# A change to a kernel

A Trainium2 kernel in Tile. Each change is traced through the code before it is run; then its result is given, and at the end why.

## The inputs

From the reference program:

~~~python
D_MODEL = 1024
BATCH = 1
SEQ = 512
DEPTH = 1
N_Q_HEADS = 8
N_KV_HEADS = 2
GROUP = N_Q_HEADS // N_KV_HEADS
HEAD_DIM = 64
ROT_DIM = HEAD_DIM // 4
ROPE_THETA = 500000.0
WINDOW = 128
ATTN_BLOCK = 128
ATTN_WIDTH = N_Q_HEADS * HEAD_DIM
KV_WIDTH = N_KV_HEADS * HEAD_DIM
HGRN_HEADS = 4
HGRN_KEY_DIM = 128
HGRN_VAL_DIM = 128
HGRN_KEY_WIDTH = HGRN_HEADS * HGRN_KEY_DIM
HGRN_WIDTH = HGRN_HEADS * HGRN_VAL_DIM
HGRN_CHUNK = 64
IN_SIZES = (ATTN_WIDTH, KV_WIDTH, KV_WIDTH,
            HGRN_KEY_WIDTH, HGRN_KEY_WIDTH, HGRN_WIDTH, HGRN_WIDTH,
            D_MODEL, D_MODEL)
IN_WIDTH = sum(IN_SIZES)
N_GROUPS = 4
EXPERTS_PER_GROUP = 8
N_EXPERTS = N_GROUPS * EXPERTS_PER_GROUP
TOP_K = 2
EXPERT_FF = 512
MOE_BLOCK = 128
NORM_EPS = 1e-6
CHUNK = 64
N_LEFT_CHUNKS = 8
BAND = (N_LEFT_CHUNKS + 1) * CHUNK
D_MIX = D_MODEL
D_ATTN = D_MIX // 2
N_HEADS = D_ATTN // HEAD_DIM
D_POOL = D_MIX - D_ATTN
POOL_WINDOWS = (2, 4, 8, 16)
N_POOL_GROUPS = len(POOL_WINDOWS)
def setup_inputs(seed=0):
    out = dict(first_inputs(seed))
    for name, value in second_inputs(seed + 1).items():
        if name != "x":
            out[name + "_2"] = value
    return out
def setup_inputs(seed=0):
    import zlib
    import numpy as np
    out = dict(_drawn_inputs(seed))
    spreads = {}
    factors = {'q_norm_w': 4.597,
     'k_norm_w': 7.335,
     'attn_sinks': 63.709,
     'hgrn_norm_w': 2.784,
     'b_router_group': 3.224,
     'q_norm_2': 7.971,
     'k_norm_2': 7.968}
    for name, (base, spread) in spreads.items():
        noise = np.random.default_rng([zlib.crc32(name.encode()), seed]).standard_normal(out[name].shape)
        drawn = base * np.exp(spread * noise) if base else spread * noise
        out[name] = __import__('jax').numpy.asarray(drawn.astype(out[name].dtype))
    for name, factor in factors.items():
        out[name] = (out[name] * factor).astype(out[name].dtype)
    return out
~~~

## The kernel

This version passes the check below. Parts that the changes do not touch are left out, as marked.

~~~python
from collections import deque
from contextlib import ExitStack
import concourse.bass as bass
import concourse.tile as tile
from concourse import mybir
from concourse._compat import with_exitstack
F32 = mybir.dt.float32
F32R = mybir.dt.float32r
I32 = mybir.dt.int32
U32 = mybir.dt.uint32
AF = mybir.ActivationFunctionType
ALU = mybir.AluOpType
# ... lines 13 to 16 left out
NT = 4
EPS = 1e-6
NEXP = 32
# ... lines 20 to 26 left out
N1, N2, F1, MX, F2, LB, HG, PSC, Q1, K1, Q2, K2, NROW = 0, 8, 16, 24, 32, 40, 48, 49, 53, 54, 55, 56, 57
def f32v(ap):
    return ap.bitcast(F32)
class Load:
    def __init__(self, tag, shape, emit, after=None):
        self.tag, self.shape, self.emit, self.after = tag, shape, emit, after
# ... lines 33 to 39 left out
class K:
# ... lines 41 to 49 left out
        self.bgs = []
        self.npr = {}
    def nm(self, s):
        self.uid += 1
        return f"{s}_{self.uid}"
    def bank(self, i):
        return self.psp.tile([128, 512], F32, tag=f"b{i}", bufs=1, name=self.nm("bank"))
    def ring(self, ids):
        st = {"n": -1}
        def nxt():
            st["n"] += 1
            return self.bank(ids[st["n"] % len(ids)])
        return nxt
    def reg(self, tag, shape, dt, pool=None):
        return (pool or (self.top if tag[0] == "M" else self.base)).tile(shape, dt, tag=tag, name=self.nm(tag))
    def split(self, hi, lo, src, pool=False):
        nc = self.nc
        nc.scalar.copy(out=hi, in_=src)
        (nc.gpsimd if pool else nc.vector).tensor_tensor(out=lo, in0=src, in1=f32v(hi), op=ALU.subtract)
    def newton(self, pool, ms, n, tag, out):
        V = self.nc.vector
# ... lines 71 to 73 left out
        V.tensor_scalar(out=w.bitcast(I32), in0=ms.bitcast(I32), scalar1=1, scalar2=None, op0=ALU.logical_shift_right)
        V.tensor_scalar(out=h, in0=ms, scalar1=-0.5, scalar2=None, op0=ALU.mult)
        yield
        V.tensor_scalar(out=y.bitcast(I32), in0=w.bitcast(I32), scalar1=-1, scalar2=0x5F3759DF,
                        op0=ALU.mult, op1=ALU.add)
        yield
        for _ in range(3):
# ... lines 81 to 96 left out
        while self.loads and self.loads[0].tag not in self.busy:
# ... lines 98 to 101 left out
    def load(self, tag, shape, emit, after=None):
# ... lines 103 to 105 left out
    def free(self, *tags):
        for t in tags:
            self.busy.discard(t)
        self.pump()
    def fill(self):
        self.pump()
        while self.items and sum("mm" in r[0] for r in self.ready) < 4:
            it = self.items[0]
            if "call" in it:
                self.ready.append((self.items.popleft(), None))
                continue
            ld = it["load"]
            if ld.tile is None:
                break
            self.items.popleft()
            raw = it["ap"](ld.tile)
            dims = raw.shape[1:]
            sl = self.sp[:, self.nslot % 4, :, :]
            self.nslot += 1
            hi, lo = sl[:, 0, :], sl[:, 1, :]
            if len(dims) > 1:
                names = "abc"[: len(dims)]
                pat = "p (" + " ".join(names) + ") -> p " + " ".join(names)
                kw = {c: d for c, d in zip(names, dims)}
                hi, lo = hi.rearrange(pat, **kw), lo.rearrange(pat, **kw)
            self.split(hi, lo, raw, pool=it.get("pool", False) and self.nslot % 3 > 0)
            ld.uses -= 1
            if ld.uses == 0:
                self.busy.discard(ld.tag)
                if ld.after:
                    ld.after()
                self.pump()
            self.ready.append((it, sl))
# ... lines 139 to 145 left out
    def advance(self):
        for b in list(self.bgs):
            if next(b, "end") == "end":
                self.bgs.remove(b)
    def until(self, cond):
        n = 0
        while not cond():
            n += 1
            assert n < 2000, "no progress"
            self.advance()
# ... lines 156 to 172 left out
    def ftile(self, load, apfn, act, post, bank, nk=8, guard=None, cols=slice(0, 512), st=None):
        nc = self.nc
        st = {} if st is None else st
# ... lines 176 to 192 left out
    def tok(self, load, apfn, act, tiles, ks, st, post, banks, first=True, last=True, guard=None, W=512):
# ... lines 194 to 233 left out
    def square(self, t, dh):
        self.nc.scalar.activation(out=self.junk, in_=self.x[:, t, 512 * dh:512 * dh + 512], func=AF.Square,
                                  accum_out=self.ss[:, t, dh:dh + 1])
    def rstd_ops(self, y, t):
        V = self.nc.vector
        c = self.base.tile([128, 3], F32, tag=f"nr{t % 2}", name=self.nm("nr"), bufs=2)
        m, w, h = (c[:, i:i + 1] for i in range(3))
        V.tensor_scalar(out=m, in0=self.ss[:, t, 0:1], scalar1=self.ss[:, t, 1:2], scalar2=D * EPS, op0=ALU.add,
                        op1=ALU.add)
        yield
        V.tensor_scalar(out=w.bitcast(I32), in0=m.bitcast(I32), scalar1=1, scalar2=None, op0=ALU.logical_shift_right)
        V.tensor_scalar(out=h, in0=m, scalar1=-0.5 / D, scalar2=None, op0=ALU.mult)
        yield
        V.tensor_scalar(out=y.bitcast(I32), in0=w.bitcast(I32), scalar1=-1, scalar2=0x5F3759DF + (5 << 23),
                        op0=ALU.mult, op1=ALU.add)
        yield
        for _ in range(3):
# ... lines 251 to 254 left out
    def rstd(self, p, *also):
        y = self.base.tile([128, 2], F32, tag="ms", name=self.nm("ms"), bufs=2)
        self.weave(*[self.rstd_ops(y[:, i:i + 1], 2 * p + i) for i in range(2)], *also)
        return y
    def norm(self, p, src, wc, act, banks, key, wait=None, also=()):
        nc, V = self.nc, self.nc.vector
        bank = self.ring(banks[:2])
        self.npr[(key, p)] = 0
        while (wait is not None and not wait()) or (p and self.npr[(key, 0)] < 8):
            yield
        vs = {}
        def turn(kk):
            v = vs[kk] = bank().rearrange("p (a b) -> p a b", a=2)
            for a in range(2):
                k = 2 * kk + a
                for i in range(2):
                    nc.tensor.transpose(v[:, a, 128 * i:128 * i + 128], src(2 * p + i)[:, 128 * k:128 * k + 128],
                                        self.ident)
# ... lines 273 to 275 left out
        for _ in range(3):
            yield
        ps = self.bank(banks[2])
# ... lines 279 to 282 left out
        nc.scalar.copy(out=rb, in_=ps[:, 0:256])
        for kk in range(5):
# ... lines 285 to 297 left out
    def nguard(self, key, p, n=4):
        return lambda g: self.npr.get((key, p), 0) >= min(8, n * g + n)
    def setup(self):
        nc, tc, ctx, a = self.nc, self.tc, self.ctx, self.a
        V = nc.vector
        ctx.enter_context(tc.manual_schedule())
        self.psp = ctx.enter_context(tc.tile_pool(name="psp", bufs=1, space=PSUM))
        b = self.base = ctx.enter_context(tc.tile_pool(name="base", bufs=1))
        self.cp = b.tile([128, P_N], F32, name="cp")
        self.par = b.tile([128, NROW], F32, name="par")
# ... lines 308 to 313 left out
        self.ident = self.cp[:, P_ID:P_ID + 128]
# ... lines 315 to 322 left out
        self.NT = self.reg("NT", [128, 2048], F32)
# ... lines 324 to 331 left out
        nc, V = self.nc, self.nc.vector
        ps = self.bank(5)
        nc.tensor.transpose(ps[:, 0:NROW], self.rows, self.ident[0:NROW, 0:NROW])
        nc.scalar.copy(out=self.par, in_=ps[:, 0:NROW])
    def params2(self):
        nc, V, par = self.nc, self.nc.vector, self.par
# ... lines 338 to 341 left out
        V.tensor_tensor(out=d[:, 0:2], in0=par[:, Q1:Q1 + 2], in1=m.to_broadcast([128, 2]), op=ALU.mult)
        yield
        V.tensor_tensor(out=d[:, 0:2], in0=d[:, 0:2], in1=mc.to_broadcast([128, 2]), op=ALU.add)
        yield
        V.tensor_scalar(out=d[:, 0:1], in0=d[:, 0:1], scalar1=0.125, scalar2=None, op0=ALU.mult)
        yield
        V.tensor_scalar(out=d[:, 2:3], in0=par[:, HG:HG + 1], scalar1=0.5, scalar2=None, op0=ALU.mult)
        yield
        V.tensor_scalar(out=d[:, 3:4], in0=par[:, Q2:Q2 + 1], scalar1=0.125, scalar2=None, op0=ALU.mult)
        yield
        V.tensor_tensor(out=lm, in0=par[:, LB:LB + 4], in1=par[:, LB + 4:LB + 8], op=ALU.max)
        yield
        V.tensor_tensor(out=l0, in0=par[:, LB:LB + 4], in1=lm, op=ALU.subtract)
        yield
        V.tensor_tensor(out=l1, in0=par[:, LB + 4:LB + 8], in1=lm, op=ALU.subtract)
# ... lines 357 to 359 left out
        V.tensor_tensor(out=lm, in0=l0, in1=l1, op=ALU.add)
# ... lines 361 to 363 left out
        V.tensor_tensor(out=lm, in0=l0, in1=lm, op=ALU.mult)
        yield
        V.tensor_scalar(out=l1, in0=lm, scalar1=-0.5, scalar2=0.5, op0=ALU.mult, op1=ALU.add)
        yield
        V.tensor_tensor(out=l0, in0=lm, in1=l1, op=ALU.add)
        yield
    def phase_a(self):
        nc, tc, a = self.nc, self.tc, self.a
        V = nc.vector
# ... lines 373 to 375 left out
        self.sp = self.reg("R5", [128, 4, 2, 512], F32R)
# ... lines 377 to 436 left out
        def tables():
            an, kk = ang[:, 0], ang[:, 1]
# ... lines 439 to 481 left out
        def weights():
# ... lines 483 to 500 left out
        def prep():
            bank = self.ring((2, 3))
            for p in range(2):
                while ev["q"] < 2 * p + 2:
                    yield
                st = pool.tile([128, 2, 10], F32, tag="pst", name=self.nm("pst"), bufs=2)
# ... lines 507 to 517 left out
                tt = slice(2 * p, 2 * p + 2)
# ... lines 519 to 530 left out
                r4 = pool.tile([128, 4, 2, 10, 8], F32, tag="sc", name=self.nm("r4"), bufs=2)
# ... lines 532 to 538 left out
                for jj in range(3):
# ... lines 540 to 545 left out
                    if jj < 2:
                        nc.scalar.mul(out=qT[:, 2 * jj:2 * jj + 2, 256 * p:256 * p + 256], in_=ps,
                                      mul=self.dcol[:, 0:1])
# ... lines 549 to 553 left out
        def attention():
# ... lines 555 to 592 left out
            def turn(i):
                P = hs.pop(i)[0]
                pt = pts[i] = pool.tile([128, 7, 128], F32, tag="pt", name=self.nm("pt"), bufs=2)
                ps = tbank()
                for n in range(4):
                    nc.tensor.transpose(ps[:, n * 128:(n + 1) * 128], P[:, n, 128:256], self.ident)
                nc.scalar.copy(out=pt[:, 0:4, :].rearrange("p a b -> p (a b)"), in_=ps)
                ps = tbank()
                for n in range(1, 4):
                    nc.tensor.transpose(ps[:, (n - 1) * 128:n * 128], P[:, n, 0:128], self.ident)
                V.tensor_copy(pt[:, 4:7, :].rearrange("p a b -> p (a b)"), ps[:, 0:384])
# ... lines 604 to 617 left out
        A = pool.tile([128, 4, 128], F32, name="at")
# ... lines 619 to 644 left out
        def hgrn():
            bank = self.ring((6, 7))
# ... lines 647 to 754 left out
        for p in range(2):
            st, tt = {}, (2 * p, 2 * p + 1)
            self.feed(self.tok(lkv, lambda t, k: t[:, k:k + 2, :], act, tt, list(range(8)), st, kv_post, (0, 1),
                               guard=lambda k, p=p: self.npr.get(("a", p), 0) > k, W=256))
            st = {}
# ... lines 760 to 793 left out
        for _ in range(4):
# ... lines 795 to 808 left out
        def tail():
# ... lines 810 to 814 left out
            self.top = tc.alloc_tile_pool(name="top", bufs=1, reuse_waits="tile")
# ... lines 816 to 827 left out
    def branch2(self, act, lzb, lbh, lwo, ma, zb):
        nc, V, tp = self.nc, self.nc.vector, self.top
# ... lines 830 to 852 left out
        def post(dh):
            def fn(t, ps):
                xv = self.x[:, t, 512 * dh:512 * dh + 512]
# ... lines 856 to 859 left out
        self.xdone = {}
# ... lines 861 to 866 left out
        V, tp = self.nc.vector, self.top
# ... lines 868 to 878 left out
    def router(self):
        nc, tp = self.nc, self.top
        V = nc.vector
# ... lines 882 to 885 left out
        for p in range(2):
            bank = self.ring((0, 1))
            tt = slice(2 * p, 2 * p + 2)
            hT2 = tp.tile([128, 2, 8, 128], F32, tag="xT4", name=self.nm("hnT"))
            lgb = None
            for dh in range(2):
                while self.xdone.get((p, dh), 0) < 2:
                    yield
                late = p and dh
                half = slice(512 * dh, 512 * dh + 512)
# ... lines 896 to 903 left out
                if dh:
                    y = self.rstd(p)
                for i in range(2):
                    t = 2 * p + i
                    self.split(self.hn[0][:, t, half], self.hn[1][:, t, half], self.x[:, t, half], pool=late)
                if not late:
                    yield
                    yield
                if p:
                    lgb = lgb or [self.bank(2)[:, 0:36], self.bank(3)[:, 0:36]]
                elif dh:
                    b2 = self.bank(2)
# ... lines 916 to 923 left out
            V.tensor_copy(self.r2[:, tt, 0], y)
            V.tensor_tensor(out=self.r2[:, tt, 1], in0=y, in1=f32v(self.r2[:, tt, 0]), op=ALU.subtract)
# ... lines 926 to 939 left out
            m8, oh = m8s[:, tt], ohs[p]
# ... lines 941 to 947 left out
            V.tensor_tensor(out=ng, in0=io[:, None, 0:4].to_broadcast([128, 2, 4]),
                            in1=gi[:, :, None].to_broadcast([128, 2, 4]), op=ALU.not_equal)
            lv = LE.rearrange("p t (g j) -> p t g j", g=4)
            V.scalar_tensor_tensor(out=lv, in0=ng[:, :, :, None].to_broadcast([128, 2, 4, 8]), scalar=-1e30, in1=lv,
# ... lines 952 to 955 left out
            V.tensor_tensor(out=oh, in0=io[:, None, None, :].to_broadcast([128, 2, 2, 32]),
                            in1=ei[:, :, :, None].to_broadcast([128, 2, 2, 32]), op=ALU.is_equal)
            V.tensor_tensor(out=self.asg[:, tt, :], in0=oh[:, 0], in1=oh[:, 1], op=ALU.add)
            for _ in range(0 if p else 3):
                yield
            ps = bank()
# ... lines 962 to 968 left out
            V.scalar_tensor_tensor(out=self.pos[:, tt, :].rearrange("p t e -> p (t e)"), in0=ps[:, 0:64], scalar=1.0,
                                   in1=self.asg[:, tt, :].rearrange("p t e -> p (t e)"), op0=ALU.add, op1=ALU.mult)
            self.quad(0, slice(2 * p, 2 * p + 2))
# ... lines 972 to 977 left out
        nm, u2, sg, se, w2 = w12[:, 0], w12[:, 1], w12[:, 2], w12[:, 3], w12[:, 4:6]
        ex = tp.tile([128, NT, 8], F32, tag="LE", name=self.nm("ex"))
        V.tensor_scalar(out=nm, in0=m8s[:, :, 0, 0], scalar1=-1.0, scalar2=None, op0=ALU.mult)
        V.tensor_scalar(out=u2, in0=m8s[:, :, 1, 0], scalar1=-1.0, scalar2=None, op0=ALU.mult)
# ... lines 982 to 988 left out
        V.tensor_tensor(out=w2.rearrange("p c t -> p t c"), in0=ex[:, :, 0:2],
                        in1=se[:, :, None].to_broadcast([128, NT, 2]), op=ALU.mult)
        V.tensor_tensor(out=u2, in0=w2[:, 0, :], in1=w2[:, 1, :], op=ALU.add)
        V.reciprocal(u2, u2)
        V.tensor_tensor(out=u2, in0=u2, in1=sg, op=ALU.mult)
        V.tensor_tensor(out=w2, in0=w2, in1=u2[:, None, :].to_broadcast([128, 2, NT]), op=ALU.mult)
        for p in range(2):
            tt, oh = slice(2 * p, 2 * p + 2), ohs[p]
            V.tensor_tensor(out=oh, in0=oh, in1=w2[:, :, tt, None].to_broadcast([128, 2, 2, 32]), op=ALU.mult)
            V.tensor_tensor(out=self.wt[:, tt, :], in0=oh[:, 0], in1=oh[:, 1], op=ALU.add)
        m1 = self.m1 = self.reg("M1", [128, 3584], F32R)
        self.wt2 = m1[:, 3072:3584].rearrange("p (t q c) -> p t q c", t=NT, c=8)
        wv, w4 = self.wt.rearrange("p t (q c) -> p t q c", c=2), self.wt2
        V.tensor_copy(w4[:, :, :, 6:8], self.cp[:, P_TOK:P_TOK + 4, None, None].to_broadcast([128, NT, 16, 2]))
        V.tensor_copy(w4[:, :, :, 0:2], wv)
        V.tensor_tensor(out=w4[:, :, :, 2:4], in0=wv, in1=f32v(w4[:, :, :, 0:2]), op=ALU.subtract)
        V.tensor_copy(w4[:, :, :, 4:6], f32v(self.r2)[:, :, None, :].to_broadcast([128, NT, 16, 2]))
    def counts(self):
        nc, V = self.nc, self.nc.vector
        ps = self.sm4()
        for m in range(NT):
            nc.tensor.matmul(ps[:, 0:32], self.one, self.asg[:, m, :], start=(m == 0), stop=(m == NT - 1))
        self.cnt = self.top.tile([128, NEXP + 1], I32, name="cnt")
# ... lines 1012 to 1025 stand in the diff
            t = self.slot[tag][:, 2048 * sub:2048 * sub + 2048].rearrange("p (k c) -> p k c", k=4)
            src = self.a[("w_gate_experts", "w_up_experts", "w_down_experts")[kind]][e, half]
            self.nc.sync.dma_start(t.rearrange("p k c -> p (k c)"), src)
            self.xw[i] = t
            self.nload += 1
    def quad(self, q, ns):
        V = self.nc.vector
        n = ns.stop - ns.start
        V.tensor_tensor(out=self.oh[:, ns, :].rearrange("p t (e c) -> p t e c", e=4),
                        in0=self.iota1[:, None, None, :].to_broadcast([128, n, 4, 64]),
                        in1=self.pos[:, ns, 4 * q:4 * q + 4, None].to_broadcast([128, n, 4, 64]), op=ALU.is_equal)
    def gather(self, q, kks=(0, 1, 2, 3), half=None):
        nc, V = self.nc, self.nc.vector
        ns = (0, 1, 2, 3) if half is None else (2 * half, 2 * half + 1)
        if not half and kks[0] == 0:
            self.xT = self.top.tile([128, 8, 256], F32, tag="xT4", name=self.nm("xT"))
        xT = self.xT
        for kk in kks:
            ps = self.sm4()
            for a in range(2):
                k = 2 * kk + a
# ... lines 1047 to 1050 left out
            for a in range(2):
                k = 2 * kk + a
                v = ps[:, 256 * a:256 * a + 256]
                w = self.par[:, N2 + k:N2 + k + 1]
                if half == 1:
                    V.scalar_tensor_tensor(out=xT[:, k, :], in0=v, scalar=w, in1=xT[:, k, :], op0=ALU.mult, op1=ALU.add)
                elif a or half == 0:
                    nc.scalar.mul(out=xT[:, k, :], in_=v, mul=w)
                else:
                    V.tensor_scalar(out=xT[:, k, :], in0=v, scalar1=w, scalar2=None, op0=ALU.mult)
    def moe(self, finish):
        nc, tp = self.nc, self.top
        V = nc.vector
        NS = len(self.SLOTS)
        m1 = self.m1
        OHT = [m1[:, 512 * i:512 * i + 512] for i in range(2)]
        yh, yl = m1[:, 1024:2048], m1[:, 2048:3072]
        acc, pr = self.ring((0, 1, 2, 3)), self.ring((4, 5, 6, 7))
        self.sm4 = pr
        last = NEXP // 2 - 1
        def proj(xT, i, between=None):
            ps = acc()
            for j in (0, 2):
                if between and j:
                    between()
                for k in range(2 * j, 2 * j + 4):
                    for e in range(2):
                        nc.tensor.matmul(ps[64 * e:64 * e + 64, :], xT[:, k, 64 * e:64 * e + 64],
# ... lines 1079 to 1081 left out
        def products(p, n, d, bank):
            ps = bank()
            o = OHT[p % 2][:, 128 * n:128 * n + 128]
            nc.tensor.matmul(ps, o, yh[:, 512 * d:512 * d + 512], start=True, stop=False)
            nc.tensor.matmul(ps, o, yl[:, 512 * d:512 * d + 512], start=False, stop=True)
            return ps
        def add(n, d, ps):
            xv = self.x[:, n, 512 * d:512 * d + 512]
            V.tensor_tensor(out=xv, in0=xv, in1=ps, op=ALU.add)
        def combine(p, ds):
            for d in ds:
                for n in range(4):
                    add(n, d, products(p, n, d, pr))
        def rows():
            wq = tp.tile([128, 2, 2], F32, tag="ws", name=self.nm("ws"), bufs=2)
            at = tp.tile([128, 2, 4], F32, tag="at4", name=self.nm("at4"), bufs=2)
# ... lines 1098 to 1106 left out
            for i in range(2):
                r = slice(64 * i, 64 * i + 64)
                V.tensor_tensor(out=wq[r, 0, :], in0=w4[r, :, i], in1=w4[r, :, 2 + i], op=ALU.add)
            V.tensor_tensor(out=wq[:, 0, :], in0=wq[:, 0, :], in1=wq[:, 1, :], op=ALU.mult)
            V.tensor_tensor(out=at, in0=w4[:, :, 6:7].to_broadcast([128, 2, 4]),
                            in1=self.cp[:, None, P_OFF:P_OFF + 4].to_broadcast([128, 2, 4]), op=ALU.subtract)
            return wq, at
        def places(at):
            for i in range(2):
                V.tensor_tensor(out=OHT[i].rearrange("p (n t) -> p n t", n=4),
                                in0=self.cp[:, None, P_IOTA:P_IOTA + 128].to_broadcast([128, 4, 128]),
                                in1=at[:, i, :, None].to_broadcast([128, 4, 128]), op=ALU.is_equal)
        self.rq = 0
        tail = self.ring((4, 5, 6, 7, 2))
        for p in range(last + 1):
            q, odd = divmod(p, 2)
# ... lines 1123 to 1128 stand in the diff
                wq, at = rows()
# ... lines 1130 to 1139 stand in the diff
                combine(p - 1, (0,))
            ps = acc()
            for k in range(4):
                nc.tensor.transpose(ps[:, 128 * k:128 * k + 128], sg[:, 128 * k:128 * k + 128], self.ident)
            nc.scalar.copy(out=sg, in_=ps)
            hT = sg.rearrange("p (k s) -> p k s", k=4)
            if odd and p < last:
                combine(p - 1, (0,))
            for d in range(2):
                if d and p < last:
                    if p:
                        combine(p - 1, (1,))
                    if odd:
                        self.gather(q + 1, (1, 2, 3))
                        nxt = rows()
                ps = acc()
                for k in range(4):
# ... lines 1157 to 1162 stand in the diff
                self.expert_loads(12 * p + 10 + 2 * d + NS)
                self.split(yh[:, 512 * d:512 * d + 512], yl[:, 512 * d:512 * d + 512], ps)
            if not odd:
# ... lines 1166 to 1190 stand in the diff
        acc, sm = self.ring((1, 2, 3)), self.ring((4, 5, 6, 7))
        def block(e, off):
            pe = tp.tile([128, 2, 4], F32, tag="ope", name=self.nm("ope"))
            we = tp.tile([128, 4, 2], F32, tag="owe", name=self.nm("owe"))
            V.tensor_copy(pe[:, 0, :, None], self.pos[:, :, bass.ds(e, 1)])
            V.tensor_copy(we[:, :, 0:1], self.wt[:, :, bass.ds(e, 1)])
            V.tensor_tensor(out=we[:, :, 1:2], in0=f32v(self.r2[:, :, 0:1]), in1=f32v(self.r2[:, :, 1:2]), op=ALU.add)
# ... lines 1198 to 1209 stand in the diff
                ps = sm()
                for j in range(4):
                    k = 4 * h + j
                    v = ps[:, 128 * j:128 * j + 128]
                    for n in range(4):
# ... lines 1215 to 1217 left out
                    V.tensor_scalar(out=xT[:, k, :], in0=v, scalar1=self.par[:, N2 + k:N2 + k + 1], scalar2=None,
# ... lines 1219 to 1223 left out
            V.tensor_copy(ws, ps[:, 0:2])
            V.tensor_tensor(out=ws[:, 0:1], in0=ws[:, 0:1], in1=ws[:, 1:2], op=ALU.mult)
            ps = sm()
            for n in range(4):
                nc.tensor.transpose(ps[:, 128 * n:128 * n + 128], f32v(oh[:, n, :]), self.ident)
# ... lines 1229 to 1239 stand in the diff
            ps = sm()
            for k in range(4):
                nc.tensor.transpose(ps[:, 128 * k:128 * k + 128], sg[:, 128 * k:128 * k + 128], self.ident)
            V.tensor_copy(sg, ps)
            hT = sg.rearrange("p (k s) -> p k s", k=4)
            for d in range(2):
                nc.sync.dma_start(wd.rearrange("p k c -> p (k c)"), a[names[2]][bass.ds(e, 1), d].rearrange(
# ... lines 1247 to 1250 left out
                self.split(yh[:, 512 * d:512 * d + 512], yl[:, 512 * d:512 * d + 512], ps)
            for n in range(4):
                for d in range(2):
                    ps = acc()
                    o = oht[:, 128 * n:128 * n + 128]
                    nc.tensor.matmul(ps, o, yh[:, 512 * d:512 * d + 512], start=True, stop=False)
                    nc.tensor.matmul(ps, o, yl[:, 512 * d:512 * d + 512], start=False, stop=True)
                    xv = self.x[:, n, 512 * d:512 * d + 512]
                    V.tensor_tensor(out=xv, in0=xv, in1=ps, op=ALU.add)
        top = nc.values_load(self.cnt[0:1, NEXP:NEXP + 1], min_val=0, max_val=S)
        with tc.If(top > CAP):
            with tc.For_i(0, NEXP, 1) as e:
                c = nc.values_load(self.cnt[0:1, bass.ds(e, 1)], min_val=0, max_val=S)
# ... lines 1264 to 1266 left out
    def ffn_plan(self, pre, raws, key, then):
        nc, a, tc = self.nc, self.a, self.tc
        V = nc.vector
# ... lines 1270 to 1284 left out
        halves = ((0, 12), (12, 10))
        gl, dls = {}, {}
        for f0, n in halves:
            for f2 in range(f0 // 2, (f0 + n) // 2):
                gl[f2] = gul(f2)
# ... lines 1290 to 1299 stand in the diff
            def fn(ps):
                t = sgs.pop(f)
                V.tensor_tensor(out=t, in0=t, in1=ps, op=ALU.mult)
                hs[f] = self.fp.tile([128, 2, S], F32R, tag="h", name=self.nm("h"), bufs=14)
                self.split(hs[f][:, 0, :], hs[f][:, 1, :], t)
            return fn
# ... lines 1306 to 1312 stand in the diff
        sts = [{} for _ in range(4)]
        for p in range(2):
            items = [gu(f, i, sts[2 * f + i], slice(256 * p, 256 * p + 256), self.nguard(key, p), post=(p == 1))
                     for f in range(2) for i in range(2)]
            for g in range(2):
                self.feed([it[g] for it in items])
# ... lines 1319 to 1325 stand in the diff
            return fn
        class H:
            def __init__(s, q):
                s.q = q
            def __getitem__(s, ix):
                return hs[ix[1]][:, s.q, ix[2]]
        ha = (H(0), H(1))
        for f0, n in halves:
            for f in range(max(2, f0), f0 + n):
                self.feed(gu(f, 0) + gu(f, 1))
# ... lines 1336 to 1338 left out
            for dh in range(2):
                for tiles, banks in ((((0, 1, 2, 3), (4, 5, 6, 7) if dh else (0, 1, 2, 3)),) if not (fin and dh) else
                                     (((0, 1), (4, 5)), ((2, 3), (6, 7)))):
                    st = {}
                    for b in range(2):
                        k0 = f0 + b * n // 2
                        self.feed(self.tok(dls[(f0, dh, b)], lambda t, k, k0=k0: t[:, k - k0, :], ha, tiles,
                                           list(range(k0, k0 + n // 2)), st, dpost(dh, fin), banks,
                                           first=(b == 0), last=(b == 1)))
# ... lines 1348 to 1353 left out
    def mixer_plan(self, then):
        nc, a, tc = self.nc, self.a, self.tc
        V = nc.vector
        w_in = a["w_in_2"][0].rearrange("(k p) c -> p k c", p=128)
        act = (Ref(), Ref())
        def sec(tag, s, after=None):
            return self.load(tag, [128, 8, 512],
                             lambda t: nc.sync.dma_start(t, w_in[:, :, 512 * s:512 * s + 512]), after=after)
        def half(tag, h):
# ... lines 1363 to 1367 left out
        def products():
            for r, t in zip(cat, ("R3", "R4")):
                r.t = self.reg(t, [128, 8, 512], F32R)
            self.busy.update(("R3", "R4"))
        cat = (Ref(), Ref())
        lqk = [half("R7", 0)]
        lv = sec("R3", 2, after=products)
        lqk.append(half("R6", 1))
        lu = sec("R7", 3)
        wo = a["w_out_2"][0].rearrange("(k p) c -> p k c", p=128)
        lo = [self.load(("R6", "R7")[dh], [128, 8, 512], lambda t, dh=dh: nc.sync.dma_start(
# ... lines 1379 to 1382 left out
        def tb():
            turnb["n"] += 1
            return self.bank(turnb["ids"][turnb["n"] % len(turnb["ids"])])
        def start():
            pool = self.mp = tc.alloc_tile_pool(name="mx", bufs=1, reuse_waits="tile")
# ... lines 1388 to 1393 left out
            nc.sync.dma_start(far, bass.AP(tensor=ext.tensor, offset=ext.offset, ap=[[0, 128], [383, 8]]))
            m["T"] = pool.tile([128, 8, 256], F32, name="relT")
            hk = m["hk"] = pool.tile([128, 8, 256], F32, name="hk", tag="qT")
            nc.sync.dma_start(hk, bass.AP(tensor=ext.tensor, offset=ext.offset, ap=[[1, 128], [383, 8], [1, 256]]))
            m["kT"] = pool.tile([128, 4, S], F32, name="kT2")
            self.busy.add("R4")
            self.bgs += [pooling(), attention(), prep(), bias()]
        self.call(start)
        def bias():
            bank = self.ring((7,))
            while done["n"].get(("k", 0), 0) < 2:
                yield
            for i in range(4):
                ps = bank()
                nc.tensor.matmul(ps, m["cb"][:, B_FLIP:B_FLIP + 128],
                                 m["hk"][:, 2 * i:2 * i + 2, :].rearrange("p a b -> p (a b)"), start=True, stop=True)
                nc.scalar.copy(out=m["T"][:, 2 * i:2 * i + 2, :].rearrange("p a b -> p (a b)"), in_=ps)
# ... lines 1411 to 1415 left out
        TAG = {("q", 0): "ta", ("k", 0): "tb", ("v", 0): "tc", ("v", 1): "td",
               ("u", 0): "ta", ("u", 1): "tb"}
        def keep(nme, h=None):
            def post(t, ps):
                key = (nme, t // 2 if h is None else h)
                if key in (("q", 1), ("k", 1)):
                    c0 = 1024 * (nme == "k")
                    m[key] = self.NT[:, c0:c0 + 1024].rearrange("p (t c) -> p t c", t=4)
                elif key not in m:
                    m[key] = self.mp.tile([128, 2, 512] if h is None else [128, NT, 256], F32, tag=TAG[key],
                                          name=self.nm(nme))
                nc.scalar.copy(out=m[key][:, t % 2 if h is None else t, :], in_=ps)
                done["n"][key] = done["n"].get(key, 0) + 1
# ... lines 1429 to 1431 left out
        def prep():
            cols = (self.dcol[:, 3:4], self.par[:, K2:K2 + 1])
            bank = self.ring((6, 7))
            for h in range(2):
                for p in range(2):
# ... lines 1437 to 1439 left out
                    st = self.mp.tile([128, 2, 8], F32, tag="pst", name=self.nm("pst"), bufs=2)
# ... lines 1441 to 1458 left out
                    for i in range(2):
# ... lines 1460 to 1464 left out
                        nc.scalar.mul(out=m[("qT", "kT")[i]][:, 2 * h:2 * h + 2, 256 * p:256 * p + 256], in_=ps,
                                      mul=cols[i])
# ... lines 1467 to 1469 left out
        def attention():
# ... lines 1471 to 1518 left out
            def turn(i, part):
                if not part:
                    pts[i] = pool.tile([128, 1280], F32, tag="pt", name=self.nm("pt"), bufs=2)
                P, pt = hd[i][0], pts[i]
                for grp, o0, w in ([([(1, 1), (2, 1), (3, 1), (3, 3)], 512, 512), ([(2, 2), (3, 2)], 1024, 256)],
                                   [([(0, 0), (1, 0), (2, 0), (3, 0)], 0, 512)])[part]:
                    ps = tb()
                    for z, (n, kb) in enumerate(grp):
                        nc.tensor.transpose(ps[:, 128 * z:128 * z + 128],
                                            P[:, OFF[n] + 128 * kb:OFF[n] + 128 * kb + 128], self.ident)
                    (V.tensor_copy if o0 == 512 else nc.scalar.copy)(out=pt[:, o0:o0 + w], in_=ps[:, 0:w])
# ... lines 1530 to 1538 left out
            for i in range(8):
# ... lines 1540 to 1547 left out
                if i:
                    turn(i - 1, 0)
                yield
                exps(i, (3,))
                if i:
                    turn(i - 1, 1)
# ... lines 1554 to 1558 left out
                if i and i % 2 == 0:
                    while min(done["n"].get(("v", p), 0) for p in range(2)) < 2:
# ... lines 1561 to 1565 left out
            turn(7, 0)
            yield
            turn(7, 1)
# ... lines 1569 to 1571 left out
        def pooling():
            cb = m["cb"]
            pds = (self.spare, self.junk)
            def means(g):
# ... lines 1576 to 1587 left out
                nc.scalar.copy(out=pds[g % 2], in_=ps)
            def mapped(g):
                ps = tb()
                nc.tensor.matmul(ps, m["pw"][:, g, :], pds[g % 2], start=True, stop=True)
                sc = self.par[:, PSC + g:PSC + g + 1]
                nc.scalar.mul(out=cat[0][:, 4 + g, :], in_=ps, mul=sc)
                V.scalar_tensor_tensor(out=cat[1][:, 4 + g, :], in0=ps, scalar=sc, in1=f32v(cat[0][:, 4 + g, :]),
                                       op0=ALU.mult, op1=ALU.subtract)
                done["pool"] = g
            for h in range(2):
                while done["n"].get(("u", h), 0) < 4:
# ... lines 1599 to 1608 left out
        def qk(h, p):
            for i, nme, banks in ((0, "q", (2 + 2 * p, 3 + 2 * p)), (1, "k", (4 - 2 * p, 5 - 2 * p))):
                self.feed(self.tok(lqk[h], lambda t, k, i=i: t[:, i, k:k + 2, :], act, (2 * p, 2 * p + 1), k8,
                                   {}, keep(nme, h), (0, 1) if h else banks, W=256, guard=None if h else lambda k: self.npr.get(("m", p), 0) > k))
# ... lines 1613 to 1624 left out
        def res(dh):
            def post(t, ps):
                xv = self.x[:, t, 512 * dh:512 * dh + 512]
                V.tensor_tensor(out=xv, in0=xv, in1=ps, op=ALU.add)
                self.square(t, dh)
                self.xdone[(t // 2, dh)] = self.xdone.get((t // 2, dh), 0) + 1
            return post
        self.call(then)
        sts = [[{} for _ in range(2)] for _ in range(2)]
        def out(p, dh, ks, banks, free, **kw):
            def guard(k):
                return free() and (done["pool"] >= k - 4 if k >= 4 else done["attn"] >= k)
            self.feed(self.tok(lo[dh], ap, cat, (2 * p, 2 * p + 1), ks, sts[p][dh], res(dh), banks, guard=guard, **kw))
        most, scored = [4, 5, 0, 1, 6, 7, 2], lambda: len(turnb["ids"]) == 2
        out(0, 0, most, (0, 1), lambda: True, last=False)
        out(0, 1, most, (5, 6), scored, last=False)
        out(1, 0, [4, 5], (7, 4), scored, last=False)
# ... lines 1642 to 1645 left out
        def end():
            self.end_phase(self.mp, "mx")
            self.free("R3", "R4")
        self.call(end)
        return act
# ... lines 1651 to 1656 stand in the diff
        nc.sync.dma_start(gain, self.a["final_norm_2"].to_broadcast([128, D]))
        o = self.reg("R0", [128, NT, D], F32)
        def gained(t, dh, eng):
            c = slice(512 * dh, 512 * dh + 512)
            eng.tensor_tensor(out=o[:, t, c], in0=self.x[:, t, c], in1=gain[:, c], op=ALU.mult)
        while self.xdone.get((1, 0), 0) < 2:
# ... lines 1663 to 1667 left out
        for p in range(2):
            while self.xdone.get((p, 1), 0) < 2:
# ... lines 1670 to 1675 left out
            y = self.rstd(p)
            for i in range(2):
# ... lines 1678 to 1681 left out
                else:
                    V.tensor_scalar(out=o[:, t, 0:512], in0=o[:, t, 0:512], scalar1=y[:, i:i + 1], scalar2=None,
                                    op0=ALU.mult)
                    nc.scalar.mul(out=o[:, t, 512:1024], in_=o[:, t, 512:1024], mul=y[:, i:i + 1])
                nc.sync.dma_start(out[0, t * 128:(t + 1) * 128, :], o[:, t, :])
            yield
    def second_block(self, out):
        def begin(act):
            for i in range(2):
                act[i].t = self.reg(f"R{i}", [128, 8, 512], F32R)
        def enter(plan, wc, key):
            def then():
# ... lines 1694 to 1700 stand in the diff
            self.bgs.append(self.final(out))
        to_ffn2 = enter(lambda: self.ffn_plan("ffn2", ("R6", "R7", "R3", "R4"), "f2", to_final), F2, "f2")
# ... lines 1703 to 1722 stand in the diff
def constants():
    import numpy as np
    f = np.float32
    p = np.zeros((128, P_N), f)
    i = np.arange(128)
# ... lines 1728 to 1749 left out
    for g, w in enumerate((2, 4, 8, 16)):
# ... lines 1751 to 1755 left out
        tt = np.arange(16)[None]
        b[:, B_PREV + 16 * g:B_PREV + 16 * g + 16] = (tt + 128 - i[:, None] < w) / f(w)
# ... lines 1758 to 1761 left out
def tile_fused(ctx: ExitStack, tc: tile.TileContext, a: dict, out: bass.AP, dbg=None):
# ... lines 1763 to 1771 left out
def host_arrays(inputs):
# ... lines 1773 to 1775 left out
    for n in ("w_gate_experts", "w_up_experts"):
        arrays[n] = np.ascontiguousarray(g[n][0].reshape(NEXP, 2, 4, 128, 512).transpose(0, 1, 3, 2, 4)).reshape(
            NEXP, 2, 128, 2048)
    arrays["w_down_experts"] = np.ascontiguousarray(
        g["w_down_experts"][0].reshape(NEXP, 4, 128, 2, 512).transpose(0, 3, 2, 1, 4)).reshape(NEXP, 2, 128, 2048)
# ... lines 1781 to 1810 left out
~~~

## The check

Each version is built for the chip and then run in the instruction-level simulator with its race detector on. The run must end, and the outputs must be finite and agree with the reference within bounds. A version can fail by a data race, a semaphore race, a deadlock, NaN or inf, wrong values, a read of memory that it has not written, or a refusal by the build. The simulator fills memory that was never written with NaN and refuses most reads of bytes that still belong to an earlier tile. Tile gives a tile its slot at its first write; tiles of one tag take their slots in the order in which the code first writes them, while other ready work may be reordered; a deadlock over slots is found when the kernel is built. The race detector takes semaphore waits and drains, with what follows from them, as order. Queue order serves between TensorE's matmuls and transposes, except in the row-tile case below; on another engine it does not order a compute instruction's write after an earlier compute instruction's read, whatever the distance. It also counts as data races, when nothing orders them, two engines on one PSUM bank and 32-partition quadrant, reads included; two matmuls from different row tiles of one tiling mode into one bank and quadrant; and two Pool instructions in which different Q7 cores both read or both write the same 16 partitions, the cores being counted from each operand's start partition. A wait on an engine's compute instruction covers its earlier compute instructions. Most reads of SBUF or PSUM bytes last written under another tensor's name are refused, padding included.

## Change 1, to the kernel above

~~~diff
--- before.py
+++ after.py
@@ -1012,14 +1012,19 @@
         V.tensor_copy(self.cnt[:, 0:NEXP], ps[:, 0:32])
         V.tensor_reduce(out=self.cnt[:, NEXP:NEXP + 1], in_=ps[:, 0:32], axis=AX.X, op=ALU.max)
     SLOTS = [(t, h) for t in ("R3", "R4", "M2", "NT", "R6", "R7", "R5", "M0") for h in range(1 if t == "NT" else 2)]
+    LAST = 6 * NEXP - 12
+    ENDS = (("R4", 0, -13), ("R4", 1, -12), ("M2", 0, -11), ("M2", 1, -10), ("NT", 0, -9), ("R6", 0, -8), ("R6", 1, -7),
+            ("R7", 0, -6), ("R7", 1, -5), ("M0", 0, -2), ("M0", 1, -1), ("R6", 0, 5))
     def expert_loads(self, upto):
         if not hasattr(self, "xw"):
             self.xw, self.nload, self.slot = {}, 0, {}
         while self.nload < min(upto, 6 * NEXP):
             i = self.nload
+            if i >= self.LAST and upto < self.LAST + self.ENDS[i - self.LAST][2] + 1 + len(self.SLOTS):
+                break
             p, r = divmod(i, 12)
             kind, half, e = r // 4, r // 2 % 2, 2 * p + r % 2
-            tag, sub = self.SLOTS[i % len(self.SLOTS)]
+            tag, sub = self.SLOTS[i % len(self.SLOTS)] if i < self.LAST else self.ENDS[i - self.LAST][:2]
             self.busy.add(tag)
             if tag not in self.slot:
                 self.slot[tag] = self.reg(tag, [128, 2048 if tag == "NT" else 4096], F32)
@@ -1123,6 +1128,8 @@
             if odd and p < last:
                 self.quad(q + 1, slice(0, 4))
             xT = self.xT[:, :, 128 * odd:128 * odd + 128]
+            if p == last:
+                finish("weights")
             G = proj(xT, 12 * p)
             if not p:
                 self.counts()
@@ -1130,10 +1137,12 @@
             sg = tp.tile([128, 512], F32, tag="sg", name=self.nm("sg"))
             nc.scalar.activation(out=sg, in_=G, func=AF.Silu, scale=wq[:, 1, odd:odd + 1])
             if p == last:
-                self.overflow()
-                finish(0)
+                self.free("R4")
             U = proj(xT, 12 * p + 4, (lambda: combine(p - 1, (0, 1))) if p == last else None)
             V.scalar_tensor_tensor(out=sg, in0=sg, scalar=wq[:, 0, odd:odd + 1], in1=U, op0=ALU.mult, op1=ALU.mult)
+            if p == last:
+                self.overflow(OHT[(last - 1) % 2], yh, yl)
+                finish("act")
             if odd and p < last:
                 self.gather(q + 1, (0,))
             elif p and p < last:
@@ -1157,6 +1166,7 @@
                     if p == last and d and k == 2:
                         for n in range(2):
                             add(n, 0, products(last, n, 0, tail))
+                        self.xdone[(0, 0)] = 2
                     for i in range(2):
                         nc.tensor.matmul(ps[64 * i:64 * i + 64, :], hT[:, k, 64 * i:64 * i + 64],
                                          self.xw[12 * p + 8 + 2 * d + i][:, k, :], start=(k == 0), stop=(k == 3))
@@ -1166,25 +1176,33 @@
                 places(at)
             elif p < last:
                 wq, at = nxt
-        finish(1)
-        for half in range(2):
-            nd = [(n, d) for d in range(0 if half else 1, 2) for n in (2 * half, 2 * half + 1)]
-            ps = [products(last, n, d, tail) for n, d in nd]
-            if half:
-                self.fill()
-                for _ in range(5):
-                    self.advance()
-            if not half:
-                for n in range(2):
-                    self.square(n, 0)
-            for (n, d), q in zip(nd, ps):
-                add(n, d, q)
+        ps = {}
+        def last_products(nd):
+            for n, d in nd:
+                ps[(n, d)] = products(last, n, d, tail)
+        def last_adds(nd):
+            for n, d in nd:
+                add(n, d, ps[(n, d)])
+        finish("stream")
+        self.advance()
+        late = ((2, 0), (3, 0))
+        last_products(late)
+        self.advance()
+        last_products(((0, 1), (1, 1), (2, 1), (3, 1)))
+        last_adds(((0, 1), (1, 1)))
+        self.xdone[(0, 1)] = 2
+        self.advance()
+        last_adds(late)
+        self.xdone[(1, 0)] = 2
+        last_adds(((2, 1), (3, 1)))
+        self.xdone[(1, 1)] = 2
+        for n in range(2):
+            for d in range(2):
                 self.square(n, d)
-            finish(2 + half)
         if self.dbg:
             self.dbg("x3", self.x)
         self.top.release()
-    def overflow(self):
+    def overflow(self, oht, yh, yl):
         nc, tc, tp, a = self.nc, self.tc, self.top, self.a
         V = nc.vector
         names = ("w_gate_experts", "w_up_experts", "w_down_experts")
@@ -1198,12 +1216,10 @@
             V.tensor_scalar(out=pe[:, 1, :], in0=pe[:, 0, :], scalar1=-float(off + 64), scalar2=None, op0=ALU.add)
             V.tensor_scalar(out=pe[:, 0, :], in0=pe[:, 0, :], scalar1=-float(off), scalar2=None, op0=ALU.add)
             oh = self.oh[:, :, 0:128]
-            r3 = self.reg("R3", [128, 4096], F32R)
-            oht, yh, yl = r3[:, 0:512], r3[:, 1024:2048], r3[:, 2048:3072]
             for i in range(2):
                 V.tensor_tensor(out=oh[:, :, 64 * i:64 * i + 64], in0=self.iota1[:, None, :].to_broadcast([128, 4, 64]),
                                 in1=pe[:, i, :, None].to_broadcast([128, 4, 64]), op=ALU.is_equal)
-            r4 = self.reg("R4", [128, 4096], F32)
+            r4 = self.reg("M2", [128, 4096], F32)
             xt4, wd = r4[:, 0:2048], r4[:, 2048:4096].rearrange("p (k c) -> p k c", k=4)
             xT = xt4[:, 0:1024].rearrange("p (k s) -> p k s", k=8)
             for h in range(2):
@@ -1229,11 +1245,12 @@
             nc.scalar.copy(out=oht, in_=ps)
             gu = [acc(), acc()]
             for i in range(2):
-                w = self.reg("M0", [128, 8, 512], F32)
-                nc.sync.dma_start(w.rearrange("p (h k) f -> p h (k f)", h=2),
-                                  a[names[i]][bass.ds(e, 1)].rearrange("o h p c -> p (o h) c"))
-                for k in range(8):
-                    nc.tensor.matmul(gu[i], xT[:, k, :], w[:, k, :], start=(k == 0), stop=(k == 7))
+                for h in range(2):
+                    w = self.reg("NT", [128, 4, 512], F32)
+                    nc.sync.dma_start(w.rearrange("p k c -> p (k c)"), a[names[i]][bass.ds(e, 1), h].rearrange(
+                        "o p c -> p (o c)"))
+                    for k in range(4):
+                        nc.tensor.matmul(gu[i], xT[:, 4 * h + k, :], w[:, k, :], start=(h + k == 0), stop=(h + k == 4))
             sg = xt4[:, 1024:1536]
             nc.scalar.activation(out=sg, in_=gu[0], func=AF.Silu, scale=ws[:, 1:2])
             V.scalar_tensor_tensor(out=sg, in0=sg, scalar=ws[:, 0:1], in1=gu[1], op0=ALU.mult, op1=ALU.mult)
@@ -1290,10 +1307,14 @@
             for dh in range(2):
                 for b in range(2):
                     dls[(f0, dh, b)] = dl(f0 + b * n // 2, n // 2, dh)
+        hr = {}
         def gpost(f):
             def fn(ps):
+                hr["t"] = self.hr
                 t = self.fp.tile([128, S], F32, tag="sg", name=self.nm("sg"), bufs=2)
-                nc.scalar.activation(out=t, in_=ps, func=AF.Silu)
+                self.until(lambda: self.rows_done == 2)
+                V.tensor_tensor(out=t, in0=ps, in1=self.NT[:, 1024:1536], op=ALU.mult)
+                nc.scalar.activation(out=t, in_=t, func=AF.Silu)
                 sgs[f] = t
             return fn
         def upost(f):
@@ -1306,7 +1327,7 @@
         def pool():
             self.fp = tc.alloc_tile_pool(name=pre, bufs=1, reuse_waits="tile")
         self.call(pool)
-        bank = self.ring((2, 3, 4, 5, 6, 7, 0, 1))
+        bank = self.ring((3, 7, 2, 4, 5, 6, 0, 1) if key == "f1" else (2, 3, 4, 5, 6, 7, 0, 1))
         def gu(f, i, st=None, cols=slice(0, 512), guard=None, post=True):
             return self.ftile(gl[f // 2], lambda t, g: t[:, i, 4 * g:4 * g + 4, 128 * (f % 2):128 * (f % 2) + 128], act,
                               (upost(f) if i else gpost(f)) if post else None, bank, guard=guard, cols=cols, st=st)
@@ -1319,7 +1340,7 @@
         def dpost(dh, fin):
             def fn(t, ps):
                 xv = self.x[:, t, 512 * dh:512 * dh + 512]
-                V.scalar_tensor_tensor(out=xv, in0=ps, scalar=0.5, in1=xv, op0=ALU.mult, op1=ALU.add)
+                V.scalar_tensor_tensor(out=xv, in0=ps, scalar=hr["t"][:, t:t + 1], in1=xv, op0=ALU.mult, op1=ALU.add)
                 if fin:
                     self.square(t, dh)
                     self.xdone[(t // 2, dh)] = self.xdone.get((t // 2, dh), 0) + 1
@@ -1651,6 +1672,53 @@
     def xnorm(self, p, wc, act, key):
         return self.norm(p, lambda t: self.x[:, t, :], wc, act, (0, 1, 6 if p else 3), key,
                          wait=lambda: self.xdone.get((p, 1), 0) == 2)
+    def xsplit(self, p, wc, act, key):
+        nc, V = self.nc, self.nc.vector
+        bank = self.ring((0, 1))
+        tt = slice(256 * p, 256 * p + 256)
+        self.npr[(key, p)] = 0
+        if not p:
+            self.hr = self.base.tile([128, 4], F32, tag="hr", name=self.nm("hr"), bufs=2)
+            self.rows_done = 0
+        vs = {}
+        def turn(kk):
+            v = vs[kk] = bank().rearrange("p (a b) -> p a b", a=2)
+            for a in range(2):
+                k = 2 * kk + a
+                for i in range(2):
+                    nc.tensor.transpose(v[:, a, 128 * i:128 * i + 128],
+                                        self.x[:, 2 * p + i, 128 * k:128 * k + 128], self.ident)
+        def parts(kk):
+            for a in range(2):
+                k = 2 * kk + a
+                nc.scalar.mul(out=act[0][:, k, tt], in_=vs[kk][:, a, :], mul=self.par[:, wc + k:wc + k + 1])
+            for a in range(2):
+                k = 2 * kk + a
+                V.scalar_tensor_tensor(out=act[1][:, k, tt], in0=vs[kk][:, a, :], scalar=self.par[:, wc + k:wc + k + 1],
+                                       in1=f32v(act[0][:, k, tt]), op0=ALU.mult, op1=ALU.subtract)
+            self.npr[(key, p)] = 2 * kk + 2
+        for dh in range(2):
+            while self.xdone.get((p, dh), 0) < 2 or (p and self.npr[(key, 0)] < 8):
+                yield
+            turn(2 * dh)
+            turn(2 * dh + 1)
+            for i in range(2):
+                parts(2 * dh + i)
+                yield
+        if key == "f1" and p:
+            for n in range(2, 4):
+                for d in range(2):
+                    self.square(n, d)
+        y = self.rstd(p)
+        V.tensor_scalar(out=self.hr[:, 2 * p:2 * p + 2], in0=y, scalar1=0.5, scalar2=None, op0=ALU.mult)
+        for _ in range(3):
+            yield
+        ps = self.bank(1)
+        for i in range(2):
+            nc.tensor.matmul(ps[:, 128 * i:128 * i + 128], y[:, i:i + 1].to_broadcast([128, 128]), self.ident,
+                             start=True, stop=True)
+        nc.scalar.copy(out=self.NT[:, 1024 + 256 * p:1280 + 256 * p], in_=ps[:, 0:256])
+        self.rows_done += 1
     def final(self, out):
         nc, V = self.nc, self.nc.vector
         gain = self.reg("R1", [128, D], F32)
@@ -1694,7 +1762,7 @@
                 self.xdone = {}
                 act = plan()
                 begin(act)
-                self.bgs += [self.xnorm(p, wc, act, key) for p in range(2)]
+                self.bgs += [(self.xnorm if key == "m" else self.xsplit)(p, wc, act, key) for p in range(2)]
             return then
         def to_final():
             self.xdone = {}
@@ -1703,20 +1771,19 @@
         to_mixer = enter(lambda: self.mixer_plan(to_ffn2), MX, "m")
         st = {}
         def finish(stage):
-            if stage == 0:
+            if stage == "weights":
+                self.xdone = {}
                 st["act"] = self.ffn_plan("ffn1", ("R3", "R4", "R6", "R7"), "f1", to_mixer)
-                self.free("R3", "R4")
-            elif stage == 1:
-                self.free("R6", "R7")
+                self.sp = self.reg("R5", [128, 4, 2, 512], F32R)
+                self.free("R3")
+            elif stage == "act":
                 self.NT = self.reg("NT", [128, 2048], F32)
                 self.spare = self.NT[:, 1536:2048]
                 begin(st["act"])
-                self.sp = self.reg("R5", [128, 4, 2, 512], F32R)
-                self.xdone = {}
-                self.bgs += [self.xnorm(p, F1, st["act"], "f1") for p in range(2)]
+                self.fill()
             else:
-                self.xdone[(stage - 2, 1)] = 2
-                self.advance()
+                self.free("R6", "R7")
+                self.bgs += [self.xsplit(p, F1, st["act"], "f1") for p in range(2)]
         self.moe(finish)
         self.run()
         self.drain()
~~~

### Trace

1. The hunks, in order.
 - `expert_loads`: `LAST = 180`; loads 180 to 191 take slots from `ENDS` and may break early. Tags R4, M2, NT, R6, R7, M0.
 - `moe`, p == 15: `finish("weights")` before G; `self.free("R4")` after G; `overflow(OHT[0], yh, yl)` and `finish("act")` after U.
 - Down loop: `self.xdone[(0, 0)] = 2`.
 - Tail of `moe`: `last_products`/`last_adds` with three `advance()` calls; banks 4, 5, 6, 7, 2 (ring `tail`) and 0, 1 (`xsplit`).
 - `overflow`: scratch moves from R3/R4/M0 to M1/M2/NT.
 - `ffn_plan`: `hr`, `until(rows_done == 2)`, gate scaled by `NT[:, 1024:1536]`, a new bank ring for f1, `dpost` scaled by `hr`.
 - `xsplit`: new generator; tag `hr`, banks 0 and 1, NT columns 1024 to 1535.
 - `second_block`: `xsplit` for f1 and f2; the new `finish` stages.

2. Expert slots. `SLOTS` has 8·2 − 1 = 15 entries, so load i < 180 sits in slot i % 15. Load 167 is R4.0, 168 R4.1, 169 and 170 M2, 171 NT, 172 and 173 R6, 174 and 175 R7, 176 and 177 R5, 178 and 179 M0. `ENDS[0] = ("R4", 0, -13)` names 180 − 13 = 167, and -12 to -5, -2 and -1 match likewise. Entry 11, `("R6", 0, 5)`, waits for load 185, which is `ENDS[5]`, R6.0. Is 191 issued before its use? It needs `upto >= 201`; the call at d = 0 gives 180 + 10 + 15 = 205, and 191 is read at d = 1. It closes there at the latest; the calls inside `proj` are left out.

3. R3 and R5 at `finish("weights")`. Their last loads are 165, 166 and 176, 177. All were read by the end of p = 14 (loads 168 to 179, and 156 to 167 before that). `ENDS` names neither tag, so new tiles there only wait for old readers. R4 holds loads 180 and 181, both gate; `self.free("R4")` stands after `G = proj(...)`.

4. Does `overflow` now overwrite live data? `OHT[(15 - 1) % 2]` is OHT[0]. Its last reader is `combine(p - 1, (0, 1))`, which `proj` runs as `between` in U, before the call. The same holds for `yh` and `yl`; p = 15 writes them afterwards by `self.split(yh[...], ...)`. OHT[1], which p = 15 needs, is untouched. M2 held loads 182 and 183 (gate), NT held 184 (up): both consumed. `NT` as `[128, 4, 512]` is 2048 elements, as its slot. The new `start=(h + k == 0)` holds only for h = k = 0, but `stop=(h + k == 4)` holds for h = 1, k = 3 only, since h = 0 gives at most 3. Closed.

5. Banks in the tail. `tail = self.ring((4, 5, 6, 7, 2))` has five banks of `bufs=1`. Trips:
 - k == 2 of d = 1: (0,0) gets 4, (1,0) gets 5; each is added at once.
 - `last_products(late)`: (2,0) gets 6, (3,0) gets 7, not added yet.
 - the next call: (0,1) gets 2, (1,1) gets 4, (2,1) gets 5, (3,1) gets 6.
 Six products are made before the first `last_adds`, over five banks. The sixth always meets the bank of the first, wherever the ring stands. Bank 6 still holds (2,0), so the matmul of (3,1) must wait for `add(2, 0, ...)`. Can that add be reached?

6. Following VectorE in code order: `last_adds(((0, 1), (1, 1)))`, then `self.xdone[(0, 1)] = 2`, then `self.advance()`, then `last_adds(late)`. What the third `advance()` issues depends on `xsplit(0)`. First advance: `xdone[(0, 0)]` is 2, so `turn(0)`, `turn(1)`, `parts(0)`, yield. Second: `parts(1)`, yield. Third: dh = 1 and `xdone[(0, 1)]` is 2, so `turn(2)`, `turn(3)`, `parts(2)`, yield. `xsplit(1)` only yields, as (1,0) is unset.

7. The third advance puts the transposes of `turn(2)` on TensorE after the matmuls of (3,1). It also puts `V.scalar_tensor_tensor(out=act[1][:, k, tt], in0=vs[kk][:, a, :], ...)` on VectorE before `add(2, 0)`. Hence:
 - TensorE: (3,1) waits for bank 6, so for VectorE's `add(2, 0)`.
 - VectorE: `add(2, 0)` stands behind the `parts(2)` operation.
 - `parts(2)` waits for `turn(2)`, which stands behind (3,1) on TensorE.
 That is a cycle. The Trainium skill's TensorE page has matmuls start and complete in program order, with only weight loads pulled ahead, and its VectorE queue is strict FIFO. A transpose is a matmul, so neither queue passes its blocked head.

8. Could the scheduler break it by issuing `add(2, 0)` earlier, or the transposes before (3,1)? Ready work may be reordered in general, but `ctx.enter_context(tc.manual_schedule())` in `setup` speaks for the written order here. How far that mode binds is not printed, so this remains the escape. The old tail made no more than four products ahead of their adds, which fit five banks.

9. Remaining places: `xsplit` arithmetic. Gate and up receive x·w without the row factor r. `gpost` multiplies the gate by r from NT before Silu; `dpost` applies 0.5·r per token from `hr`. The product equals the old normalised form. `y` broadcast against `ident` gives y[n] on every partition. NT rows are written by `xsplit` before reads, since `self.until(lambda: self.rows_done == 2)` precedes the read.

10. Can that `until` starve? The first `gpost` runs only for p == 1 items, whose second half needs `npr >= 8`. By then both `xdone` halves of p = 1 are set, and p = 0 is past its parts, so a few yields finish both rows. For f1 the held banks are 3, 7, 2, 4, clear of 0 and 1; banks 0 and 1 come at f = 3, after the rows. For f2 the mixer's last `out` calls are left out, so the banks they hold when `xsplit(0)` starts cannot be told.

11. Sums of squares. Rows 0 and 1 are squared at the end of `moe`, and `xsplit(0)` reaches `rstd` only in later advances; rows 2 and 3 are squared inside `xsplit(1)` before its `rstd`. Both writes precede the reads. `hr` adds a few dozen bytes per partition; no sum can be formed.

12. Weighing. Slots, overflow scratch, NT and the arithmetic close. The tail does not: six products over five single-buffer banks, with VectorE work dependent on later transposes placed before the freeing add. In written order the cycle is certain and independent of data. The forecast is a deadlock over PSUM bank 6, probably found during the build; reordering by the scheduler is the only visible way past it.

Verdict before the run: it deadlocks (chance of passing: 14 in 100).

### Result

The version deadlocked.

~~~text
DeadlockException: Deadlock detected!
Tile bank_736_7034 (needed by I-7035, InstMatmult from kernel.py::1090) is waiting for a slot of tag 'b6' of pool 'psp' (bufs=1); all of that tag's slots are held by bank_731_7015.
Tile R3_755_7337 (needed by I-7338, InstDMACopy from kernel.py::1296) is waiting for a slot of tag 'R3' of pool 'base' (bufs=1); all of that tag's slots are held by R3_605_6106.
If the tiles on a line above must be live at the same time, raise bufs= for their tag or give some of them another tag.
  line 1874, in kernel: with _tile.TileContext(nc) as tc:
~~~

## Trying a fix

Steps 5 to 7 found it: `bank_731_7015` is product (2,0), `bank_736_7034` is (3,1), on b6. The R3 line is likely downstream. The repair here frees bank 6 without awaiting later transposes. `xsplit(0)` also takes bank 1 for its broadcast, a bank that `xsplit(1)`'s turns use too.

~~~diff
--- before.py
+++ after.py
@@ -1189,9 +1189,10 @@
         last_products(late)
         self.advance()
-        last_products(((0, 1), (1, 1), (2, 1), (3, 1)))
+        last_products(((0, 1), (1, 1), (2, 1)))
         last_adds(((0, 1), (1, 1)))
         self.xdone[(0, 1)] = 2
         self.advance()
         last_adds(late)
+        last_products(((3, 1),))
         self.xdone[(1, 0)] = 2
         last_adds(((2, 1), (3, 1)))
@@ -1714,4 +1715,6 @@
         for _ in range(3):
             yield
+        while not p and self.npr[(key, 1)] % 4:
+            yield
         ps = self.bank(1)
         for i in range(2):
~~~

Five products now stand ahead of their adds, on banks 6, 7, 2, 4 and 5. The transposes of `turn(2)` precede (3,1), whose bank 6 is freed by an add already written, so the cycle is gone. The added wait ends when `xsplit(1)` runs its next `parts`. The main risk is a hidden fault in f2, where the banks held by the left-out `out` calls may meet the earlier start of `xsplit(0)`. Chance of passing: 70 in 100.

The patched version passed the check.

The passing run bears out the move of the (3,1) product, which cures the fault. It gives up issuing that product before the third `advance()`; the rest of the change stays. Issuing `last_adds(late)` before that `advance()` is another place to mend. No run tested the bank 1 wait alone, so neither its need nor its effect is proven. The f2 risk rested on left-out `out` calls. The patched version was not run on a chip.

## Why change 1 failed

The one-slot rule comes from the code and the message: each bank tag has `bufs=1`, so a product that reuses a bank waits for the add that frees it. That add must not stand, on its own engine, behind work that needs TensorE instructions queued after the waiting product. Before the change at most four products stood ahead of their adds, which five banks could hold.

On a chip. The build stops while the instructions are being ordered, so no program exists and nothing reaches a chip.

The trace in hindsight. The forecast was right. Step 5 decided it by its count, and steps 6 and 7 supplied the cycle through the third `advance()`. Step 8 left open how far `manual_schedule()` binds; the result settles that no reordering rescued this version. Step 2 rested partly on left-out `proj` lines, and step 10 left the mixer's banks before f2 open. The patched version passed with both in place, so neither stopped it under the check; the pass does not show which banks the mixer holds.

To carry over. When a change issues several matmuls into a ring of single-buffered PSUM banks before draining any, count the live tiles against the ring. Check too whether work placed before the freeing instruction on its engine depends on TensorE work queued behind the blocked matmul.
